# A change to a kernel

A Trainium2 kernel in raw Bass. Each change is traced through the code before it is run; then its result is given, and at the end why.

## The inputs

From the reference program:

~~~python
D_MODEL = 1024
BATCH = 1
SEQ = 512
DEPTH = 2
GRID_W = 64
N_FOURIER_GROUPS = 4
FOURIER_GROUP_DIM = 128
D_FOURIER = N_FOURIER_GROUPS * FOURIER_GROUP_DIM
N_Q_HEADS = 8
N_KV_HEADS = 2
HEAD_DIM = 64
D_ATTN = N_Q_HEADS * HEAD_DIM
D_KV = N_KV_HEADS * HEAD_DIM
ROPE_AXIS_DIM = HEAD_DIM // 2
ROPE_THETA = 10000.0
Q_BLOCK = 128
D_GATE = D_MODEL
SPLITS = [D_FOURIER,
          D_FOURIER + D_ATTN,
          D_FOURIER + D_ATTN + D_KV,
          D_FOURIER + D_ATTN + 2 * D_KV,
          D_FOURIER + D_ATTN + 2 * D_KV + D_GATE]
D_IN_PROJ = D_FOURIER + D_ATTN + 2 * D_KV + 2 * D_GATE
PEER_HEADS = 8
PEER_N_KEYS = 128
PEER_N_EXPERTS = PEER_N_KEYS * PEER_N_KEYS
PEER_TOPK = 16
PEER_QUERY_DIM = 256
PEER_HALF = PEER_QUERY_DIM // 2
PEER_TOKEN_BLOCK = 128
DEEPNORM_ALPHA = (2.0 * DEPTH) ** 0.25
DEEPNORM_BETA = (8.0 * DEPTH) ** -0.25
LN_EPS = 1e-5
RMS_EPS = 1e-6
kernel_name = "hybrid_fnet_gqa_peer_deepnorm_encoder"
_drawn_inputs = setup_inputs
def setup_inputs(seed: int = 0) -> dict:
    key = jax.random.key(seed)
    ks = jax.random.split(key, 20)
    nrm = jax.random.normal
    f32 = jnp.float32
    x = nrm(ks[0], (BATCH, SEQ, D_MODEL), f32)
    ln0_g = 1.0 + 0.02 * nrm(ks[1], (D_MODEL,), f32)
    ln0_b = 0.02 * nrm(ks[2], (D_MODEL,), f32)
    w_in = nrm(ks[3], (DEPTH, D_MODEL, D_IN_PROJ), f32) * D_MODEL ** -0.5
    b_gate = 0.01 * nrm(ks[4], (DEPTH, 2, D_MODEL), f32)
    q_norm_g = 1.0 + 0.02 * nrm(ks[5], (DEPTH, HEAD_DIM), f32)
    k_norm_g = 1.0 + 0.02 * nrm(ks[6], (DEPTH, HEAD_DIM), f32)
    w_branch_fourier = nrm(ks[7], (DEPTH, D_FOURIER, D_MODEL), f32) * D_FOURIER ** -0.5
    w_branch_attn = nrm(ks[8], (DEPTH, D_ATTN, D_MODEL), f32) * D_ATTN ** -0.5
    w_out = nrm(ks[9], (DEPTH, D_MODEL, D_MODEL), f32) * (DEEPNORM_BETA * D_MODEL ** -0.5)
    ln1_g = 1.0 + 0.02 * nrm(ks[10], (DEPTH, D_MODEL), f32)
    ln1_b = 0.02 * nrm(ks[11], (DEPTH, D_MODEL), f32)
    peer_w_query = nrm(ks[12], (DEPTH, D_MODEL, PEER_HEADS * PEER_QUERY_DIM), f32) * D_MODEL ** -0.5
    peer_sub_keys = nrm(ks[13], (DEPTH, PEER_HEADS, 2, PEER_N_KEYS, PEER_HALF), f32) * PEER_HALF ** -0.5
    peer_u = nrm(ks[14], (DEPTH, PEER_N_EXPERTS, D_MODEL), f32) * D_MODEL ** -0.5
    peer_v = nrm(ks[15], (DEPTH, PEER_N_EXPERTS, D_MODEL), f32) * (DEEPNORM_BETA * PEER_HEADS ** -0.5)
    ln2_g = 1.0 + 0.02 * nrm(ks[16], (DEPTH, D_MODEL), f32)
    ln2_b = 0.02 * nrm(ks[17], (DEPTH, D_MODEL), f32)
    return {"x": x, "ln0_g": ln0_g, "ln0_b": ln0_b, "w_in": w_in, "b_gate": b_gate,
            "q_norm_g": q_norm_g, "k_norm_g": k_norm_g,
            "w_branch_fourier": w_branch_fourier, "w_branch_attn": w_branch_attn,
            "w_out": w_out, "ln1_g": ln1_g, "ln1_b": ln1_b,
            "peer_w_query": peer_w_query, "peer_sub_keys": peer_sub_keys,
            "peer_u": peer_u, "peer_v": peer_v, "ln2_g": ln2_g, "ln2_b": ln2_b}
def setup_inputs(seed=0):
    import zlib
    import numpy as np
    out = dict(_drawn_inputs(seed))
    spreads = {}
    factors = {'b_gate': 8.0, 'q_norm_g': 8.0, 'k_norm_g': 8.0}
    for name, (base, spread) in spreads.items():
        noise = np.random.default_rng([zlib.crc32(name.encode()), seed]).standard_normal(out[name].shape)
        drawn = base * np.exp(spread * noise) if base else spread * noise
        out[name] = __import__('jax').numpy.asarray(drawn.astype(out[name].dtype))
    for name, factor in factors.items():
        out[name] = (out[name] * factor).astype(out[name].dtype)
    return out
~~~

## The kernel

This version passes the check below. Parts that the changes do not touch are left out, as marked.

~~~python
from contextlib import ExitStack
import concourse.bass as bass
from concourse import mybir
F32 = mybir.dt.float32
F32R = mybir.dt.float32r
F16 = mybir.dt.float16
U32 = mybir.dt.uint32
ALU = mybir.AluOpType
ACT = mybir.ActivationFunctionType
AX_X = mybir.AxisListType.X
P = 128
S, D, DEPTH = 512, 1024, 2
TB, KD = S // P, D // P
# ... lines 14 to 16 left out
NORMED = HEADS + KV_HEADS
QKV = (HEADS + 2 * KV_HEADS) * HD
RH, KEYS, TOPK = 8, 128, 16
ALPHA = (2.0 * DEPTH) ** 0.25
LN_EPS, RMS_EPS = 1e-5, 1e-6
SCALE = float(HD) ** -0.5
LOWEST = -3.0e38
GATE_SCALE = 2.0 ** 15
# ... lines 25 to 70 left out
        self.sem, self.pre, self.per = sem, pre, per
    def at(self, layer, n):
        return self.pre + layer * self.per + n
class Chain:
    def __init__(self, eng, sem, base):
        self.eng, self.sem, self.base, self.n = eng, sem, base, 0
    def mark(self, ins):
        self.n += 1
        ins.then_inc(self.sem, 1)
        return self.n
    def wait(self, n=None):
        self.eng.wait_ge(self.sem, self.base + (self.n if n is None else n))
    def link(self, ins):
        self.mark(ins)
        self.wait()
def build(nc, x, stream, keys, ln0, ln1, ln2, qk_gain, gate_bias, consts, out):
    ctx = ExitStack()
    with ctx:
        def sb(name, shape, dt=F32):
            return ctx.enter_context(nc.sbuf_tensor(name, shape, dt))
        def sem(name):
            return ctx.enter_context(nc.semaphore(name))
        def tally(name, pre, per):
            return Tally(sem(name), pre, per)
        X = sb("X", [P, TB, D])
# ... lines 96 to 101 left out
        LNP = sb("LNP", [P, 2, D])
        QKG = sb("QKG", [P, 2, HD])
        GB = sb("GB", [P, 2, KD])
        stats = sb("stats", [P, TB, 2, 6])
        mv = sb("mv", [P, TB, 2])
        rs = sb("rs", [P, 4, TB * NORMED])
# ... lines 108 to 197 left out
        bank = [ctx.enter_context(nc.psum_tensor(f"bank{i}", [P, S], F32)) for i in range(8)]
# ... lines 199 to 210 left out
        x_normed = tally("x_normed", TB, 2 * TB)
# ... lines 212 to 270 left out
        gate_in = [tally(f"gate_in{i}", 0, 16 * n) for i, n in enumerate((NG - EG + EG // 2, EG // 2))]
# ... lines 272 to 294 left out
        seven_added = tally("seven_added", 7, 7 * SG)
        scaled = tally("scaled", 0, TB)
        gate_tail = tally("gate_tail", 0, 2)
        acc_zero = tally("acc_zero", 0, 1)
        acc_step = tally("acc_step", 0, 6)
        first_halves = tally("first_halves", 0, 3)
# ... lines 301 to 306 stand in the diff
        went_on = sem("went_on")
        FILL = [("gf", m) for m in range(KD)] + [("wf", m) for m in range(KD)] + [("ga", m) for m in range(KD)]
        FILL_LEN = {"gf": KD, "wf": GROUPS, "ga": KD}
        FILL_DFT, FILL_Q, FILL_QK, FILL_FIRST, FILL_LAST, FILL_TURNED, FILL_VALUES = 10, 12, 4, 4, 4, 3, 4
        FILL_HALF = 4
        FILL_END = [sum(FILL_LEN[k] for k, _ in FILL[:i + 1]) for i in range(len(FILL))]
# ... lines 313 to 324 left out
        def by_block(tbs):
            return [(tb, h) for tb in tbs for h in range(2)]
        def by_half(tbs):
            return [(tb, h) for h in range(2) for tb in tbs]
# ... lines 329 to 349 left out
        TURN_WITHIN = {(1, 1): 2, (0, 2): 3}
# ... lines 351 to 354 left out
        def _(sp):
            flat = stream.rearrange("l n p w -> (l n) p w")
            for s in range(LANDINGS):
                for tb in (2 * s, 2 * s + 1):
                    sp.dma_start(X[:, tb, :], x[tb * P:(tb + 1) * P]).then_inc(x_in[tb], 16)
                if s == 0:
                    sp.dma_start(LNP[:], ln0.partition_broadcast(P)).then_inc(ln_in.sem, 16)
                sp.dma_start(landing[s][:], flat[s]).then_inc(landed[s], 16)
                if s == 0:
                    sp.dma_start(C[:], consts).then_inc(const_in, 16)
            def rounds(first, end, ahead):
                with sp.Fori(first, end) as r:
                    for s in range(LANDINGS):
                        sp.wait_ge(split.sem, r * (2 * LANDINGS) + 2 * (s - LANDINGS + 1 + ahead))
                        sp.dma_start(landing[s][:], flat[r * LANDINGS + s]).then_inc(landed[s], 16)
            def wide_rows(l, n):
                quarters = flat[l * NP + P_OUT + 2 * n:l * NP + P_OUT + 2 * n + 2]
                for s in range(LANDINGS):
                    sp.wait_ge(split.sem, split.at(l, 2 * (P_OUT + 2 * n + s - LANDINGS + 1)))
                    sp.dma_start(landing[s][:].rearrange("p (c w) -> p c w", c=2),
                                 quarters[:, :, s * PIECE // 2:(s + 1) * PIECE // 2].rearrange("c p w -> p c w")
                                 ).then_inc(landed[s], 16)
            def seven_pieces(l):
                def up_piece(k, s):
                    n = S_FIRST + 2 * k + s
                    sp.wait_ge(split.sem, split.at(l, 2 * (n - LANDINGS + 1)))
                    sp.dma_start(landing[s][:], flat[4 * k + (l * NP + P_UV + 4 + 2 * s)]).then_inc(landed[s], 16)
                def down_piece(k, s):
                    sp.dma_start(vraw[s][:].rearrange("p c w -> p (c w)"),
                                 flat[4 * k + (l * NP + P_UV + 5 + 2 * s)]).then_inc(v_landed[s].sem, 16)
                def plain_piece(n, s, piece):
                    sp.wait_ge(split.sem, split.at(l, 2 * (n + s - LANDINGS + 1)))
                    sp.dma_start(landing[s][:], flat[l * NP + piece]).then_inc(landed[s], 16)
# ... lines 388 to 391 left out
                for s in range(2):
                    sp.wait_ge(spilled[s].sem, spilled[s].at(l, 16 * (S // 64)))
                sp.wait_ge(gate_tail.sem, gate_tail.at(l, 2))
                for s in range(2):
                    down_piece(0, s)
                with sp.Fori(0, SG - 1) as k:
                    up_piece(k + 1, 0)
                    up_piece(k + 1, 1)
                    sp.wait_ge(v_low.sem, v_low.at(l, 7 * k + (P4 + 1)))
                    down_piece(k + 1, 0)
                    sp.wait_ge(v_low.sem, v_low.at(l, 7 * k + 7))
# ... lines 403 to 408 left out
            for l in range(DEPTH):
                fewer = l * (NS - NP)
                rounds(begin, (l * NP + P_OUT) // LANDINGS, fewer)
                for n in range(2):
                    wide_rows(l, n)
                rounds((l * NP + P_OUT + 4) // LANDINGS, (l * NP + P_VA) // LANDINGS, fewer)
# ... lines 415 to 427 stand in the diff
                return x[:, h * PIECE // 2:(h + 1) * PIECE // 2]
            def by_chunks(x, h):
                return x[:].rearrange("p (c h w) -> p h c w", c=2, h=2)[:, h]
            def low_half(s, h, halves=in_two):
                nc.gpsimd.tensor_tensor(halves(part_l[s], h), halves(landing[s], h), halves(part_h[s], h).bitcast(F32),
                                        ALU.subtract).then_inc(split.sem, 1)
            def split_round(l, r, skipped, halves=in_two, sevens=None):
                for s in range(LANDINGS):
                    pool.wait_ge(landed[s], l * (8 * NS) + (r * 16 + 16))
                    pool.wait_ge(used.sem, used.at(l, r * LANDINGS + (s - SPLITS + 1)))
                    pool.sem_inc(went_on, 1)
                    for h in range(2):
                        if sevens is not None:
                            pool.wait_ge(seven_done.sem, seven_done.at(l, sevens[s][h]))
                        nc.gpsimd.tensor_scalar(halves(part_h[s], h), halves(landing[s], h), 1.0, 0.0, ALU.mult,
                                                ALU.add).then_inc(high_part.sem, 1)
                        pool.wait_ge(high_part.sem, high_part.at(l, r * (2 * LANDINGS) + (2 * (s - skipped) + h + 1)))
                        low_half(s, h, halves)
            def first_round():
                pool.wait_ge(x_normed.sem, 2)
                for s in range(LANDINGS):
                    pool.wait_ge(landed[s], 16)
                    pool.sem_inc(went_on, 1)
# ... lines 451 to 453 left out
            def low_round(l, r):
                for s in range(LANDINGS):
                    pool.sem_inc(went_on, 1)
# ... lines 457 to 459 left out
            def seven_lows(l, k):
# ... lines 461 to 464 left out
                def down_low(i):
                    pool.wait_ge(v_high.sem, v_high.at(l, 7 * k + (i + 1)))
                    nc.gpsimd.tensor_tensor(unit(part_l, i), block_of(*UNIT_BLOCK[i]), unit(part_h, i).bitcast(F32),
                                            ALU.subtract).then_inc(v_low.sem, 1)
                def table_sum(n, lows, out, left, right):
# ... lines 470 to 472 left out
                    nc.gpsimd.tensor_tensor(block_of(*out), block_of(*left), block_of(*right),
                                            ALU.subtract).then_inc(t_added.sem, 1)
                b11, b12, b21, b22 = (0, 0), (0, 1), (1, 0), (1, 1)
                pool.sem_inc(went_on, 1)
# ... lines 477 to 489 left out
            def pieces_of(l):
# ... lines 491 to 494 left out
                for s in range(LANDINGS):
                    for h in range(2):
                        pool.sem_inc(went_on, 1)
# ... lines 498 to 505 left out
                split_round(l, S_DOWN // LANDINGS, A_PIECES + 2 * SG, in_two,
                            [[7 * SG - 7 + (P4 + 1), 7 * SG - 7 + (P7 + 1)], [7 * SG, 7 * SG]])
                with pool.Fori(S_DOWN // LANDINGS + 1, NS // LANDINGS) as r:
                    split_round(l, r, A_PIECES + 2 * SG)
            first_round()
            pieces_of(0)
# ... lines 512 to 520 stand in the diff
                act.wait_ge(root_in.sem, count)
                nc.scalar.activation(rs[:, 1, cols], rs[:, 0, cols], ACT.Sqrt).then_inc(root_out.sem, 1)
            def xt_parts(tbs, banks, at, order=by_block):
                for i, (tb, h) in enumerate(order(tbs)):
                    act.wait_ge(xt_bank.sem, at(i + 1))
                    nc.scalar.copy(XTh[:, 4 * h:4 * h + 4, tb * P:(tb + 1) * P],
# ... lines 527 to 532 stand in the diff
                    w = slice(h * PIECE // 2, (h + 1) * PIECE // 2)
                    nc.scalar.copy(part_h[s][:, w], landing[s][:, w]).then_inc(high_part.sem, 1)
            root(1, slice(0, 2))
            first_highs(0)
            xt_parts([0, 1], TURN_LOW, lambda n: n)
            first_highs(1)
            root(2, slice(2, 4))
            with act.Fori(0, DEPTH) as l:
                xt_parts([2, 3], TURN_HIGH, lambda n: xt_bank.at(l, n))
                act.wait_ge(x_normed.sem, x_normed.at(l, 0))
                act.dma_start(LNP[:], ln1[l].partition_broadcast(P)).then_inc(ln_in.sem, 16)
# ... lines 544 to 548 left out
                root(root_in.at(l, 1), slice(0, TB * HEADS))
# ... lines 550 to 572 left out
                def fill_gates(u):
                    for i, (kind, m) in enumerate(FILL):
# ... lines 575 to 577 left out
                        dst, w, done = (Gf, 0, gatef) if kind == "gf" else (Ga, 1, gatea)
                        nc.scalar.activation(dst[:, m, :], bank[6 + i % 2][:], ACT.Sigmoid,
                                             bias=GB[:, w, m:m + 1]).then_inc(done.sem, 1)
                def stack_copy(i):
                    act.wait_ge(qk_turned.sem, qk_turned.at(l, i + 1))
                    dst = stacked(i)
                    nc.scalar.copy(dst, bank[i % 6][0:dst.shape[0], :]).then_inc(qk_copied.sem, 1)
# ... lines 585 to 587 left out
                for i in range(HEADS):
                    if i == HEADS // 2:
                        root(root_in.at(l, 2), slice(TB * HEADS, TB * NORMED))
# ... lines 591 to 611 left out
                for u in range(32):
# ... lines 613 to 615 left out
                    nc.scalar.activation(prob[:, u % 2, :], bank[u % 2][:], ACT.Exp, bias=att[:, 1, u:u + 1],
                                         scale=SCALE, accum_out=att[:, 2, u:u + 1]).then_inc(exped.sem, 1)
# ... lines 618 to 645 left out
                act.wait_ge(x_normed.sem, x_normed.at(l, TB))
                act.dma_start(LNP[:], ln2[l].partition_broadcast(P)).then_inc(ln_in.sem, 16)
# ... lines 648 to 698 left out
                for tb in range(TB):
# ... lines 700 to 704 left out
                    nc.scalar.activation(wth[:, ts], bank[4 + tb][:, 2 * P:3 * P], ACT.Copy,
                                         scale=GATE_SCALE).then_inc(w_split.sem, 1)
                early_piece(E_BEFORE - 1, 0, True)
                high_ahead(0, E_BEFORE + 1)
                def gate_block(b):
                    for k in range(2):
                        act.wait_ge(spilled[k].sem, spilled[k].at(l, 16 * b))
                        for q in range(8):
                            act.wait_ge(gated.sem, gated.at(l, 16 * b + (8 * k + q + 1)))
                            dst = spill[:, k, :, 4 * q:4 * q + 4, :].rearrange("p g t j -> p t g j")
                            nc.scalar.activation(dst, bank[4 + q % 4][:].rearrange("p (t g j) -> p t g j", t=4, j=CG),
                                                 ACT.Copy, scale=1.0 / GATE_SCALE).then_inc(gate_copied.sem, 1)
# ... lines 717 to 739 left out
                def scale_rows(tbs):
                    for tb in tbs:
                        nc.scalar.activation(X[:, tb, :], X[:, tb, :], ACT.Copy, scale=ALPHA).then_inc(scaled.sem, 1)
# ... lines 743 to 770 left out
                def up_high(k, s, h, ready):
                    act.wait_ge(landed[s], l * (8 * NS) + (16 * k + (8 * S_FIRST + 16)))
                    act.wait_ge(*ready)
                    w = slice(h * PIECE // 2, (h + 1) * PIECE // 2)
# ... lines 775 to 783 left out
                def seven_group(k, par, last):
                    def multiplied(n):
                        return seven_done.sem, seven_done.at(l, 7 * k + n)
                    def added(n):
# ... lines 788 to 793 left out
                    act.wait_ge(*added(1))
# ... lines 795 to 803 left out
                    act.wait_ge(*added(4))
                    down_high(P4)
                    act.wait_ge(*multiplied(P5 + 1))
                    act.wait_ge(*added(2))
                    down_high(P7)
                    activate(k + 1, 2, None)
                    act.wait_ge(*added(3))
# ... lines 811 to 846 left out
                down_highs(1, 1, (used.sem, used.at(l, S_DOWN + 2)), 2)
                with act.Fori(1, EG // 2 - 1) as m:
                    for par in range(2):
                        down_highs(2 * m + par, par, (used.sem, used.at(l, 4 * m + (S_DOWN + 2 * par))), 2 * m + (par + 1))
                for par in range(2):
                    down_highs(EG - 2 + par, par, (used.sem, used.at(l, S_DOWN + 2 * (EG - 2 + par))), None)
# ... lines 853 to 862 stand in the diff
            def inv_root(ch, n_out, cols):
                v, r0 = rs[:, 2, cols], rs[:, 1, cols]
                a, r = rs[:, 0, cols], rs[:, 3, cols]
                nc.vector.reciprocal(a, v).then_inc(root_in.sem, 1)
                dve.wait_ge(root_out.sem, n_out)
                ch.link(nc.vector.scalar_tensor_tensor(out=a, in0=v, scalar=-0.5, in1=r0, op0=ALU.mult, op1=ALU.mult))
                ch.link(nc.vector.tensor_tensor(a, a, r0, ALU.mult))
                ch.link(nc.vector.scalar_tensor_tensor(out=r, in0=a, scalar=1.5, in1=r0, op0=ALU.add, op1=ALU.mult))
            def half_stats(ch, tb, h, rows=None):
                ch.mark(nc.vector.bn_stats(stats[:, tb, h, :], X[:, tb, h * S:(h + 1) * S] if rows is None else rows))
            def norm_root(ch, pair, n_root, n_par):
                ch.wait()
                cols = slice(2 * pair, 2 * pair + 2)
                for tb in (2 * pair, 2 * pair + 1):
                    ch.mark(nc.vector.bn_aggr(mv[:, tb, :], stats[:, tb, :, :].rearrange("p a b -> p (a b)")))
                ch.wait()
                ch.link(nc.vector.tensor_scalar(rs[:, 2, cols], mv[:, cols, 1], LN_EPS, None, ALU.add))
# ... lines 880 to 903 stand in the diff
                    xb = X[:, tb, :]
                    ch.link(nc.vector.scalar_tensor_tensor(out=xb, in0=xb, scalar=mv[:, tb, 0:1], in1=LNP[:, 0, :],
                                                           op0=ALU.subtract, op1=ALU.mult))
                    nc.vector.scalar_tensor_tensor(out=xb, in0=xb, scalar=rs[:, 3, tb:tb + 1], in1=LNP[:, 1, :],
                                                   op0=ALU.mult, op1=ALU.add).then_inc(x_normed.sem, 1)
            def low_parts(tbs, banks, at, order=by_block):
                for i, (tb, h) in enumerate(order(tbs)):
                    dve.wait_ge(xt_high.sem, at(i + 1))
                    part = XTh[:, 4 * h:4 * h + 4, tb * P:(tb + 1) * P].bitcast(F32)
                    nc.vector.tensor_tensor(XTl[:, 4 * h:4 * h + 4, tb * P:(tb + 1) * P],
                                            bank[banks[i]][:].rearrange("p (k t) -> p k t", k=4),
                                            part, ALU.subtract).then_inc(xt_low.sem, 1)
            pre = Chain(dve, dve_step, 0)
# ... lines 917 to 927 left out
            with dve.Fori(0, DEPTH) as l:
                dve.sem_clear(dve_step)
                ch = Chain(dve, dve_step, 0)
                def gained(w):
                    g4 = QKG[:, w, :].rearrange("p (r c d) -> p r c d", r=2, c=2)
                    cos_g, sin_g = tables[:, w, 0, :, :], tables[:, w, 1, :, :]
                    ch.mark(nc.vector.tensor_tensor(cos_g, cos, QKG[:, w, :].unsqueeze(1).broadcast_to([P, TB, HD]),
                                                    ALU.mult))
                    for c in range(2):
                        half = [x.rearrange("p t (r c d) -> p t r c d", r=2, c=2)[:, :, :, c, :] for x in (sin_g, sin)]
                        ch.mark(nc.vector.tensor_tensor(
                            half[0], half[1], g4[:, :, 1 - c, :].unsqueeze(1).broadcast_to([P, TB, 2, HD // 4]), ALU.mult))
                def norm_heads(a, b, first, turn, n_root):
                    n = b - a
                    part = qkv[:, :, a * HD:b * HD]
                    ch.link(nc.vector.tensor_tensor(turn[:, 0], part, part, ALU.mult))
                    cols = slice(first, first + TB * n)
                    ch.link(nc.vector.tensor_reduce(rs[:, 2, cols].rearrange("p (t h) -> p t h", t=TB),
                                                    turn[:, 0].rearrange("p t (h d) -> p t h d", d=HD), AX_X, ALU.add))
                    ch.link(nc.vector.tensor_scalar(rs[:, 2, cols], rs[:, 2, cols], 1.0 / HD, RMS_EPS, ALU.mult,
                                                    ALU.add))
                    inv_root(ch, n_root, cols)
                def rope_straight(a, b, first, w, turn):
# ... lines 951 to 954 left out
                    r = rs[:, 3, first:first + TB * n].rearrange("p (t h) -> p t h", t=TB).unsqueeze(3).broadcast_to(
                        [P, TB, n, HD])
                    ch.link(nc.vector.tensor_tensor(part, part, r, ALU.mult))
                    ch.mark(nc.vector.tensor_tensor(turn[:, 0].rearrange("p t (h d) -> p t h d", d=HD), part, cos_g,
                                                    ALU.mult))
                def rope_crossed(a, b, w, turn):
# ... lines 961 to 963 left out
                    for q in range(4):
                        ch.mark(nc.vector.tensor_tensor(
                            turn[:, 1].rearrange(quarter, q=4, d=HD // 4)[:, :, :, q, :],
                            flat.rearrange(quarter, q=4, d=HD // 4)[:, :, :, q ^ 1, :],
                            tables[:, w, 1, :, q * (HD // 4):(q + 1) * (HD // 4)].unsqueeze(2).broadcast_to(
                                [P, TB, n, HD // 4]), ALU.mult))
                def rope_sum(a, b, turn, done):
                    ch.wait()
                    nc.vector.tensor_tensor(qkv[:, :, a * HD:b * HD], turn[:, 0], turn[:, 1],
                                            ALU.add).then_inc(done.sem, 1)
# ... lines 974 to 979 left out
                nc.vector.tensor_tensor(even_odd[:, :, 1, :], xfT[:, :, 0:HALF], xfT[:, :, HALF:S], ALU.subtract)
                nc.vector.tensor_tensor(even_odd[:, :, 0, 1:HALF], xfT[:, :, 1:HALF], xfT[:, :, HALF + 1:S], ALU.add)
# ... lines 982 to 984 left out
                nc.vector.tensor_tensor(mid_l[0:1].rearrange("p g c -> p (g c)"), bank[CHAN_BANK[0]][0:1, :],
                                        mid_h[0:1].rearrange("p g c -> p (g c)").bitcast(F32),
                                        ALU.subtract).then_inc(chan_low.sem, 1)
                for g in range(GROUPS):
                    dve.wait_ge(chan_high.sem, chan_high.at(l, g + 2))
                    nc.vector.tensor_tensor(Zl[:, g, :, :].rearrange("p a c -> p (a c)"), bank[CHAN_BANK[g + 1]][:],
                                            Zh[:, g, :, :].rearrange("p a c -> p (a c)").bitcast(F32),
                                            ALU.subtract).then_inc(chan_low.sem, 1)
                rope_sum(0, HEADS, q_turn, q_roped)
                for g in range(GROUPS):
                    if g == GROUPS // 2:
                        for h in range(2):
                            dve.wait_ge(q_high.sem, q_high.at(l, h + 1))
                            nc.vector.tensor_tensor(q_split[:, 2 * h:2 * h + 2, :, 1, :],
                                                    qkv[:, 2 * h:2 * h + 2, 0:S].rearrange("p t (h d) -> p t h d", d=HD),
                                                    q_split[:, 2 * h:2 * h + 2, :, 0, :].bitcast(F32),
                                                    ALU.subtract).then_inc(q_low.sem, 1)
# ... lines 1002 to 1020 left out
                def row_max(u):
                    dve.wait_ge(scored.sem, scored.at(l, u + 1))
                    ch.link(nc.vector.tensor_reduce(att[:, 0, u:u + 1], bank[u % 2][:], AX_X, ALU.max))
                    nc.vector.tensor_scalar(att[:, 1, u:u + 1], att[:, 0, u:u + 1], -SCALE, None,
                                            ALU.mult).then_inc(max_ready.sem, 1)
                def o_rest(j):
                    dve.wait_ge(o_high.sem, o_high.at(l, j + 1))
                    nc.vector.tensor_tensor(oTl[:, j, :], bank[4 + j % 2][:], oTh[:, j, :].bitcast(F32),
                                            ALU.subtract).then_inc(o_low.sem, 1)
                def fill_products(u):
                    for i, (kind, m) in enumerate(FILL):
# ... lines 1032 to 1035 left out
                        nc.vector.tensor_tensor(Gf[:, m, :], Gf[:, m, :], bank[6 + i % 2][:],
                                                ALU.mult).then_inc(yf_gated.sem, 1)
                row_max(0)
                for u in range(32):
# ... lines 1040 to 1045 left out
                    nc.vector.tensor_scalar(prob[:, u % 2, :], prob[:, u % 2, :], attr[:, u:u + 1], None,
                                            ALU.mult).then_inc(prob_ready.sem, 1)
                    if u in Y_UNITS:
                        g = Y_UNITS.index(u)
                        dve.wait_ge(y_high.sem, y_high.at(l, g + 1))
                        nc.vector.tensor_tensor(yTl[:, g, :], yf[:, g, :], yTh[:, g, :].bitcast(F32),
                                                ALU.subtract).then_inc(y_low.sem, 1)
# ... lines 1053 to 1056 left out
                def mixed_rest(m):
                    dve.wait_ge(mixed_high.sem, mixed_high.at(l, m + 1))
                    nc.vector.tensor_tensor(XTl[:, m, :], bank[m % 4][:], XTh[:, m, :].bitcast(F32),
                                            ALU.subtract).then_inc(mixed_low.sem, 1)
                dve.wait_ge(yf_gated.sem, yf_gated.at(l, KD))
                for m in range(KD):
# ... lines 1063 to 1065 left out
                    nc.vector.tensor_tensor(mix, mix, Ga[:, m, :], ALU.mult).then_inc(ya_gated.sem, 1)
                    dve.wait_ge(ya_gated.sem, ya_gated.at(l, m + 1))
                    nc.vector.tensor_tensor(mix, mix, Gf[:, m, :], ALU.add).then_inc(mixed.sem, 1)
# ... lines 1069 to 1071 left out
                for tb in range(TB):
                    dve.wait_ge(*first_ready(l, tb))
                    xs = X[:, tb, 0:S]
                    nc.vector.scalar_tensor_tensor(out=xs, in0=xs, scalar=ALPHA, in1=bank[4 + tb][:],
                                                   op0=ALU.mult, op1=ALU.add).then_inc(resid.sem, 1)
                    dve.wait_ge(resid.sem, resid.at(l, tb + 1))
                    half_stats(ch, tb, 0)
                for pair in range(2):
                    for tb in (2 * pair, 2 * pair + 1):
                        dve.wait_ge(*rows_ready(l, 0, tb, P_OUT + 4))
                        xs = X[:, tb, S:D]
                        nc.vector.scalar_tensor_tensor(out=xs, in0=xs, scalar=ALPHA, in1=bank[tb][:],
                                                       op0=ALU.mult, op1=ALU.add).then_inc(resid.sem, 1)
# ... lines 1085 to 1089 left out
                def best(width, scores, vals, idx):
                    n0 = ch.n
                    for half in (0, 8):
                        for tb in range(TB):
                            ch.wait(ch.n - (TB - 1) if ch.n - n0 >= TB else n0)
                            ch.mark(nc.vector.max(vals(tb)[:, half:half + 8], scores(tb)))
                        for tb in range(TB):
                            ch.wait(ch.n - (TB - 1))
                            ch.mark(nc.vector.max_index(idx(tb)[:, half:half + 8], vals(tb)[:, half:half + 8],
                                                        scores(tb)))
                        if half == 0:
                            for tb in range(TB):
                                ch.wait(ch.n - (TB - 1))
                                ch.mark(nc.vector.match_replace(scores(tb), vals(tb)[:, 0:8], scores(tb), LOWEST))
                for h in range(RH):
                    dve.wait_ge(ks_copied.sem, ks_copied.at(l, h + 1))
                    dve.sem_inc(went_on, 1)
# ... lines 1107 to 1109 left out
                    ch.wait()
                    for n in (1, 2, 3, 4, 0):
                        rows, wide = (1 << n if n < 4 else 1), TOPK >> n
# ... lines 1113 to 1120 left out
                    ch.wait()
                    dve.sem_inc(went_on, 1)
                    dve.wait_ge(head_cut.sem, head_cut.at(l, h + 1))
                    dve.sem_inc(went_on, 1)
                    best(LEVELS[-1] + 1, lambda tb: cand[:, tb, :], lambda tb: sv[:, tb, h, :],
                         lambda tb: pos[:, tb, h, :])
                ch.wait()
                s3 = sv[:].rearrange("p t h k -> p (t h) k")
                ch.link(nc.vector.tensor_copy(gsum[:, 0, :].unsqueeze(2), s3[:, :, 0:1]))
                nc.vector.tensor_tensor(s3, s3, gsum[:, 0, :].unsqueeze(2).broadcast_to([P, TB * RH, TOPK]),
                                        ALU.subtract).then_inc(sv_shifted.sem, 1)
# ... lines 1132 to 1142 left out
                ch.wait()
# ... lines 1144 to 1161 left out
                ch.wait()
                ch.link(nc.vector.reciprocal(gsum[:, 2, :], gsum[:, 1, :]))
                for tb in range(TB):
                    e = route[:, tb, 2, :].rearrange("p (h k) -> p h k", h=RH)
                    rc = gsum[:, 2, tb * RH:(tb + 1) * RH].unsqueeze(2).broadcast_to([P, RH, TOPK])
                    nc.vector.tensor_tensor(e, e, rc, ALU.mult).then_inc(routed.sem, 1)
# ... lines 1168 to 1174 left out
                def hot_rows(b, first):
                    for q in range(8):
# ... lines 1177 to 1188 left out
                        nc.vector.tensor_tensor(hot2l[:, slot], hot2[:, slot], spread(wtl), ALU.mult).then_inc(hots.sem, 1)
                dve.wait_ge(w_rest.sem, w_rest.at(l, TB))
                dve.sem_inc(went_on, 1)
# ... lines 1192 to 1196 left out
                def weigh(q, par, half):
                    for c in (2 * half, 2 * half + 1):
                        nc.vector.tensor_tensor(bank[c][:], acts_in[par][:, c, :], gate[par][:, :, c],
                                                ALU.mult).then_inc(w_full.sem, 1)
                    for c in (2 * half, 2 * half + 1):
                        dve.wait_ge(w_high.sem, w_high.at(l, CG * q + (CG + c + 1)))
                        nc.vector.tensor_tensor(Wl[par][:, c, :], bank[c][:], Wh[par][:, c, :].bitcast(F32),
                                                ALU.subtract).then_inc(w_low.sem, 1)
# ... lines 1205 to 1228 left out
                def gate_chunk(a, c):
# ... lines 1230 to 1232 left out
                    nc.vector.tensor_tensor(bank[c][:], bank[c][:], gate[0][:, :, c], ALU.mult).then_inc(w_full.sem, 1)
                def gate_cross(a, par, p):
# ... lines 1235 to 1240 left out
                    nc.vector.tensor_tensor(a11, a11, gate[0][:, 0:HALF, c], ALU.mult).then_inc(w_full.sem, 1)
                    dve.wait_ge(w_full.sem, w_full.at(l, CG * a + (2 * p + 1)))
                    nc.vector.tensor_tensor(sum_of[par][:, S3, p, :], a11, a21, ALU.subtract)
                def sums(a, par, p):
# ... lines 1245 to 1248 left out
                    nc.vector.tensor_tensor(s_of(S1), s_of(S1), w1[:, HALF:S], ALU.add).then_inc(s_added.sem, 1)
                    dve.wait_ge(s_added.sem, s_added.at(l, 6 * a + (3 * p + 1)))
                    nc.vector.tensor_tensor(s_of(S2), s_of(S1), w0[:, 0:HALF], ALU.subtract).then_inc(s_added.sem, 1)
                    dve.wait_ge(s_added.sem, s_added.at(l, 6 * a + (3 * p + 2)))
                    nc.vector.tensor_tensor(s_of(S4), w1[:, 0:HALF], s_of(S2), ALU.subtract).then_inc(s_added.sem, 1)
                def raw_lows(a, par, p):
# ... lines 1255 to 1258 left out
                    nc.vector.tensor_tensor(raw_l[par][:, A12:A22 + 1, p, :], halves_of(bank[2 * p + 1][:]),
                                            raw_h[par][:, A12:A22 + 1, p, :].bitcast(F32),
                                            ALU.subtract).then_inc(s_bank.sem, 1)
                def sum_lows(a, par, p):
                    dve.wait_ge(s_high.sem, s_high.at(l, 6 * a + (3 * p + 3)))
                    nc.vector.tensor_tensor(sum_l[par][:, :, p, :], sum_of[par][:, :, p, :],
                                            sum_h[par][:, :, p, :].bitcast(F32), ALU.subtract).then_inc(s_low.sem, 1)
                def end_lows(half):
                    for c in (2 * half, 2 * half + 1):
                        dve.wait_ge(w_high.sem, w_high.at(l, c + 1))
                        nc.vector.tensor_tensor(end_l[:, c, :], bank[c][:], end_h[:, c, :].bitcast(F32),
                                                ALU.subtract).then_inc(w_low.sem, 1)
                x11, x12, x21, x22 = (X[:, 2 * t:2 * t + 2, h * S:(h + 1) * S] for t in range(2) for h in range(2))
                INTO = {P1: [x11, acc], P2: [x11], P3: [x12], P5: [x12, x22], P4: [x21], P7: [x21, x22], P6: [acc]}
                def add_seven(k, par, i):
                    dve.wait_ge(seven_added.sem, seven_added.at(l, 7 * k + i))
                    dve.wait_ge(seven_done.sem, seven_done.at(l, 7 * k + (i + 1)))
                    for j in range(2):
                        for dst in INTO[i]:
                            ins = nc.vector.tensor_tensor(dst[:, j, :], dst[:, j, :],
                                                          bank[4 + 2 * ((par + i) % 2) + j][:],
                                                          ALU.subtract if i == P4 else ALU.add)
# ... lines 1281 to 1317 left out
                def gather_seven(group, half, step):
                    dst, j = [(x12, 0), (x21, 0), (x12, 1), (x21, 1), (x22, 0), (x22, 1)][2 * step + half]
                    dve.wait_ge(seven_added.sem, seven_added.at(l, 7 * SG))
                    dve.wait_ge(y_added.sem, y_added.at(l, 4 * group + (2 * half + 1)))
                    nc.vector.tensor_tensor(dst[:, j, :], dst[:, j, :], acc[:, j, :], ALU.add).then_inc(acc_step.sem, 1)
# ... lines 1323 to 1344 left out
                def last_half(tb, h):
# ... lines 1346 to 1351 left out
                    rows = bank[2 * tb + h][:]
                    nc.vector.tensor_tensor(rows, X[:, tb, h * S:(h + 1) * S], rows, ALU.add).then_inc(y_resid.sem, 1)
                def last_stats(tb, h, n):
                    dve.wait_ge(y_resid.sem, y_resid.at(l, n))
                    half_stats(ch, tb, h, bank[2 * tb + h][:])
                for h in range(2):
                    for tb in range(2):
                        last_half(tb, h)
                        last_stats(tb, h, 2 * h + tb + 1)
                norm_root(ch, 0, root_out.at(l, 5), ln_in.at(l, 32))
# ... lines 1362 to 1370 stand in the diff
                for tb in (2, 3):
                    with dve.If_lt(dve.to_reg(l), DEPTH - 1):
                        low_parts([tb - 2], TURN_LOW[2 * tb - 4:2 * tb - 2], lambda n: xt_high.at(l, 3 * TB + 2 * tb - 4 + n))
                    last_half(tb, 1)
                    last_stats(tb, 1, tb + 5)
                norm_root(ch, 1, root_out.at(l, 6), ln_in.at(l, 32))
                steps = ch.n
                with dve.If_lt(dve.to_reg(l), DEPTH - 1):
                    normed_banks(ch, (2, 3))
# ... lines 1380 to 1387 stand in the diff
                nc.tensor.matmul(dst, sth, mvh, start=first, stop=False)
                nc.tensor.matmul(dst, sth, mvl, start=False, stop=False)
                return nc.tensor.matmul(dst, stl, mvh, start=False, stop=last)
            def turn_x(tbs, banks, normed, low=None, order=by_block):
                for i, (tb, h) in enumerate(order(tbs)):
                    if h == 0:
                        pe.wait_ge(x_normed.sem, normed(tb + 1))
                    if low is not None:
                        pe.wait_ge(xt_low.sem, low(i))
                    for k in range(4):
                        c = 4 * h + k
                        ins = nc.tensor.transpose(bank[banks[i]][:, k * P:(k + 1) * P],
                                                  X[:, tb, c * P:(c + 1) * P], ident)
                    ins.then_inc(xt_bank.sem, 1)
            pe.sem_inc(seven_done.sem, 1)
            pe.wait_ge(const_in, 16)
            turn_x([0, 1], TURN_LOW, lambda n: n)
            with pe.Fori(0, DEPTH) as l:
# ... lines 1406 to 1408 left out
                def columns(n, banks, kc, movh, movl):
                    for c, b in enumerate(banks):
                        if c % (len(banks) // 2) == 0:
                            ph, pl = piece(n, n % 2, c // (len(banks) // 2))
                        for k in range(kc):
                            w = slice((c * kc + k) * P, (c * kc + k + 1) * P)
# ... lines 1415 to 1417 left out
                for pair in range(2):
                    for n in range(2):
                        ph, pl = piece(P_Q + n, (P_Q + n) % 2)
                        for tb in (2 * pair, 2 * pair + 1):
                            pe.wait_ge(xt_low.sem, xt_low.at(l, 2 * tb + 1 + n - TB))
                            for k in range(4):
                                if k == 2:
                                    piece(P_Q + n, (P_Q + n) % 2, 1)
                                if k == 2 and (n, tb) in TURN_WITHIN:
                                    rows = TURN_WITHIN[n, tb]
                                    turn_x([rows], TURN_HIGH[2 * rows - 4:2 * rows - 2], lambda m: x_normed.at(l, m - TB))
                                kk, ts, w = 4 * n + k, slice(tb * P, (tb + 1) * P), slice(k * S, (k + 1) * S)
# ... lines 1430 to 1435 left out
                for tb in range(TB):
                    pe.wait_ge(q_copied.sem, q_copied.at(l, tb // 2 + 1))
                    for k in range(KD):
                        if k % (KD // 2) == 0:
                            ph, pl = piece(P_KV, P_KV % 2, k // (KD // 2))
                        ts, w = slice(tb * P, (tb + 1) * P), slice(k * 256, (k + 1) * 256)
# ... lines 1442 to 1459 left out
                for g in range(GROUPS):
                    pe.wait_ge(chan_low.sem, chan_low.at(l, g + 2))
                    yc, ys = bank[COS_BANK[g]][:, 0:NCOS], bank[SIN_BANK[g]][:, 0:HALF]
                    for a in range(2):
                        w = slice(a * NCOS, (a + 1) * NCOS)
                        product(yc, Zh[:, g, a, :], Zl[:, g, a, :], ph[:, w], pl[:, w], a == 0, False)
                    w = slice(T_MID, T_MID + NCOS)
                    product(yc, mid_h[0:1, g, :], mid_l[0:1, g, :], ph[0:1, w], pl[0:1, w], False, True)
                    for a in range(2):
                        w = slice(T_SIN + a * HALF, T_SIN + (a + 1) * HALF)
# ... lines 1470 to 1673 left out
                def dense_gates(b, first):
                    for q in range(16):
# ... lines 1676 to 1679 left out
                        for t in range(4):
                            dst = bank[4 + q % 4][:, t * P:(t + 1) * P]
# ... lines 1682 to 1784 left out
def shape_tables():
# ... lines 1786 to 1801 left out
    scale = 1.0 / np.sqrt(float(S * P))
    pos_dft = np.zeros((P, PIECE))
    for a in range(2):
        rows = b[a * P:(a + 1) * P]
# ... lines 1806 to 1865 left out
~~~

## The check

Each version is built for the chip and then run in the instruction-level simulator with its race detector on. The run must end, and the outputs must be finite and agree with the reference within bounds. A version can fail by a data race, a semaphore race, a deadlock, NaN or inf, wrong values, a read of memory that it has not written, or a refusal by the build. The simulator fills memory that was never written with NaN and refuses most reads of bytes that still belong to an earlier tile.

## Change 1, to the kernel above

~~~diff
--- before.py
+++ after.py
@@ -301,6 +301,7 @@
         y_resid = tally("y_resid", 0, 2 * TB)
         x_centred = sem("x_centred")
         x_scaled = sem("x_scaled")
+        x_last = sem("x_last")
         x_out = sem("x_out")
         out_done = sem("out_done")
         dve_step = sem("dve_step")
@@ -415,13 +416,13 @@
                 seven_pieces(l)
                 rounds((l * NP + P_VA) // LANDINGS, (l * NP + P_UV) // LANDINGS, fewer + (S_DOWN + 4 - P_VA))
                 begin = (l + 1) * NP // LANDINGS
-            for tb in range(TB):
-                if tb < TB - 1:
-                    sp.wait_ge(x_out, tb + 1)
-                else:
-                    sp.wait_ge(x_normed.sem, x_normed.at(DEPTH - 1, TB + 1))
+            for tb, added in enumerate((1, 2, 4)):
+                sp.wait_ge(x_out, added)
                 sp.dma_start(out[tb * P:(tb + 1) * P], X[:, tb, :]).then_inc(out_done, 16)
-            sp.wait_ge(out_done, 16 * TB)
+            sp.wait_ge(x_last, 1)
+            sp.dma_start(out[3 * P:4 * P, 0:S], X[:, 3, 0:S]).then_inc(out_done, 16)
+            sp.wait_ge(out_done, 16 * (TB + 1))
+        TAIL_ROWS = [(0, slice(0, D)), (1, slice(0, D)), (2, slice(0, S)), (2, slice(S, D))]
         @block.gpsimd
         def _(pool):
             def in_two(x, h):
@@ -512,9 +513,9 @@
             with pool.Fori(1, DEPTH) as l:
                 split_round(l, 0, 0)
                 pieces_of(l)
-            for tb in range(TB - 1):
-                pool.wait_ge(x_scaled, tb + 1)
-                nc.gpsimd.tensor_tensor(X[:, tb, :], X[:, tb, :], LNP[:, 1, :], ALU.add).then_inc(x_out, 1)
+            for n, (tb, w) in enumerate(TAIL_ROWS):
+                pool.wait_ge(x_scaled, n + 1)
+                nc.gpsimd.tensor_tensor(X[:, tb, w], X[:, tb, w], LNP[:, 1, w], ALU.add).then_inc(x_out, 1)
         @block.scalar
         def _(act):
             def root(count, cols):
@@ -527,6 +528,9 @@
                                    bank[banks[i]][:].rearrange("p (k t) -> p k t", k=4)).then_inc(xt_high.sem, 1)
             for k in range(2):
                 act.sem_inc(spilled[k].sem, 16)
+            def scaled_rows(tb, w, n_centred):
+                act.wait_ge(x_centred, n_centred)
+                nc.scalar.activation(X[:, tb, w], X[:, tb, w], ACT.Copy, scale=rs[:, 3, tb:tb + 1]).then_inc(x_scaled, 1)
             def first_highs(s):
                 act.wait_ge(landed[s], 16)
                 for h in range(2):
@@ -853,10 +857,14 @@
                 root(root_in.at(l, 5), slice(0, 2))
                 with act.If_lt(act.to_reg(l), DEPTH - 1):
                     xt_parts([0, 1], TURN_LOW, lambda n: xt_bank.at(l, 3 * TB + n))
+                with act.If_eq(act.to_reg(l), DEPTH - 1):
+                    for tb in range(2):
+                        scaled_rows(tb, slice(0, D), 2 * tb + 2)
                 root(root_in.at(l, 6), slice(2, 4))
-            for tb in range(TB - 1):
-                act.wait_ge(x_centred, tb + 1)
-                nc.scalar.activation(X[:, tb, :], X[:, tb, :], ACT.Copy, scale=rs[:, 3, tb:tb + 1]).then_inc(x_scaled, 1)
+            for h in range(2):
+                scaled_rows(2, slice(h * S, (h + 1) * S), 4 + h + 1)
+            act.wait_ge(x_last, 2)
+            act.dma_start(out[3 * P:4 * P, S:D], X[:, 3, S:D]).then_inc(out_done, 16)
         @block.vector
         def _(dve):
             dve.sem_inc(seven_added.sem, 7)
@@ -880,24 +888,32 @@
                 inv_root(ch, n_root, cols)
                 dve.wait_ge(ln_in.sem, n_par)
                 dve.sem_inc(went_on, 1)
-            def centred(ch, tb, to_x):
-                halves = [(bank[2 * tb + h][:], slice(h * S, (h + 1) * S)) for h in range(2)]
-                for rows, w in halves:
-                    ch.mark(nc.vector.scalar_tensor_tensor(out=X[:, tb, w] if to_x else rows, in0=rows,
-                                                           scalar=mv[:, tb, 0:1], in1=LNP[:, 0, w],
-                                                           op0=ALU.subtract, op1=ALU.mult))
-                ch.wait()
-                return halves
+            def banks_of(tb):
+                return [(bank[2 * tb + h][:], slice(h * S, (h + 1) * S)) for h in range(2)]
+            def centre(dst, rows, tb, w):
+                return nc.vector.scalar_tensor_tensor(out=dst, in0=rows, scalar=mv[:, tb, 0:1], in1=LNP[:, 0, w],
+                                                      op0=ALU.subtract, op1=ALU.mult)
+            def scale_and_shift(rows, tb, w):
+                return nc.vector.scalar_tensor_tensor(out=X[:, tb, w], in0=rows, scalar=rs[:, 3, tb:tb + 1],
+                                                      in1=LNP[:, 1, w], op0=ALU.mult, op1=ALU.add)
             def normed_banks(ch, tbs):
                 for tb in tbs:
-                    for rows, w in centred(ch, tb, False):
-                        ins = nc.vector.scalar_tensor_tensor(out=X[:, tb, w], in0=rows, scalar=rs[:, 3, tb:tb + 1],
-                                                             in1=LNP[:, 1, w], op0=ALU.mult, op1=ALU.add)
+                    for rows, w in banks_of(tb):
+                        ch.mark(centre(rows, rows, tb, w))
+                    ch.wait()
+                    for rows, w in banks_of(tb):
+                        ins = scale_and_shift(rows, tb, w)
                     ins.then_inc(x_normed.sem, 1)
-            def centred_rows(ch, tbs):
+            def centred_rows(tbs):
                 for tb in tbs:
-                    centred(ch, tb, True)
-                    dve.sem_inc(x_centred, 1)
+                    for rows, w in banks_of(tb):
+                        centre(X[:, tb, w], rows, tb, w).then_inc(x_centred, 1)
+            def last_rows(ch, tb):
+                for rows, w in banks_of(tb):
+                    ch.mark(centre(rows, rows, tb, w))
+                ch.wait()
+                for rows, w in banks_of(tb):
+                    scale_and_shift(rows, tb, w).then_inc(x_last, 1)
             def layer_norm(ch, pair, n_root, n_par):
                 norm_root(ch, pair, n_root, n_par)
                 for tb in (2 * pair, 2 * pair + 1):
@@ -1362,9 +1378,9 @@
                 steps = ch.n
                 with dve.If_lt(dve.to_reg(l), DEPTH - 1):
                     normed_banks(ch, (0, 1))
-                ch.n = steps
                 with dve.If_eq(dve.to_reg(l), DEPTH - 1):
-                    centred_rows(ch, (0, 1))
+                    centred_rows((0, 1))
+                    dve.sem_inc(dve_step, ch.n - steps)
                 for tb in (2, 3):
                     last_half(tb, 0)
                     last_stats(tb, 0, tb + 3)
@@ -1380,8 +1396,8 @@
                     low_parts([2, 3], TURN_HIGH, lambda n: xt_high.at(l, 4 * TB + n))
                 ch.n = steps
                 with dve.If_eq(dve.to_reg(l), DEPTH - 1):
-                    centred_rows(ch, (2,))
-                    normed_banks(ch, (3,))
+                    centred_rows((2,))
+                    last_rows(ch, 3)
         @block.tensor
         def _(pe):
             def product(dst, sth, stl, mvh, mvl, first, last):
~~~

### Trace

1. The diff, hunk by hunk.
 - Semaphores: adds `x_last`.
 - SP tail: waits `x_out` at 1, 2, 4 for rows 0, 1, 2, then `x_last` at 1 for the left half of block 3. The final wait becomes 16*(TB+1).
 - `TAIL_ROWS`: four (tb, slice) entries.
 - Pool tail: four adds with `LNP[:, 1, w]`, waiting `x_scaled` at n+1.
 - ACT: new `scaled_rows`. It runs for tb 0 and 1 inside the layer loop under `If_eq`, and for two halves of tb 2 after the loop. ACT then issues a DMA of the right half of block 3.
 - DVE helpers: `centred` is split into `banks_of` and `centre`, and `scale_and_shift` is taken out of `normed_banks`. `centred_rows` no longer uses the chain, and `last_rows` is new.
 - DVE first branch: `ch.n = steps` is removed and `sem_inc(dve_step, ch.n - steps)` added.
 - DVE last branch: `last_rows(ch, 3)` replaces `normed_banks(ch, (3,))`.

2. Output count. SP issues three full-row DMAs plus one half, and ACT issues one half. That is 5 DMAs, 5*16 = 80. `sp.wait_ge(out_done, 16 * (TB + 1))` is 16*5 = 80. Only the full total is waited on, so mixed partial completions of DMAs from two issuers cannot meet it early. Coverage of `out`: rows 0-127, 128-255, 256-383, then rows 384-511 in columns 0:512 (SP) and 512:1024 (ACT). This is complete and disjoint.

3. `x_centred`. In the last layer, `centred_rows((0, 1))` gives one increment per half, attached to the instruction: tb0 gives 1, 2 and tb1 gives 3, 4. Later `centred_rows((2,))` gives 5, 6. ACT waits 2*0+2 = 2 for tb0, 2*1+2 = 4 for tb1, then 4+0+1 = 5 and 4+1+1 = 6. Each wait covers exactly the columns that ACT then rewrites. Only DVE increments it, and its queue is strict FIFO. In layer 0 neither engine's `If_eq` body runs, so the count stays 0.

4. `x_scaled` and `x_out`. ACT increments after tb0, tb1, tb2 left and tb2 right, giving 1..4. Pool's n = 0..3 waits 1..4 over `TAIL_ROWS` = (0, all), (1, all), (2, 0:512), (2, 512:1024), which is the same order. `x_out` reaches 1, 2, 3, 4, and SP's `enumerate((1, 2, 4))` maps tb2 to 4, both halves. Could Pool's eight cores make a later add finish before an earlier one? Each core handles its share in order, and completion joins all eight, so count 4 implies all four are done.

5. The chain on DVE, the subtlest edit. At `steps = ch.n` after `norm_root(ch, 0, ...)`, every mark up to `steps` has been waited on, because `inv_root` ends in `link`. `normed_banks(ch, (0, 1))` then traces two marks per tb, so `ch.n` = steps+4.
 - Layer 0: hardware runs those four marks, reaching steps+4.
 - Layer 1: that body is skipped. `dve.sem_inc(dve_step, ch.n - steps)` adds 4.
 Both paths agree at steps+4. The sequencer increment is not a completion signal, which the Trainium skill's PSUM page warns about. Does anything rely on it as one? No mark is pending when it fires, and the next chain wait, at the head of the second `norm_root`, comes after four `half_stats` marks. It asks for steps+8, which only all four completions can supply. The centring instructions it stands in for are not read by DVE again; ACT waits on their own `x_centred`.

6. Second branch. `steps` is taken again, `normed_banks(ch, (2, 3))` traces four marks, and `ch.n = steps` is restored before `If_eq`. In layer 1 the skipped marks do not exist in the semaphore, so `last_rows` marks steps+1 and steps+2 and waits steps+2. Both are real completions. At the loop top `sem_clear(dve_step)` follows only the layer 0 path, whose `normed_banks` marks were waited on per tb.

7. Removed wait in `centred_rows`. Do later DVE instructions clash with unfinished centring of blocks 0 and 1? Centring reads banks 0..3, `mv[:, 0:2]` and LNP, and writes X blocks 0 and 1. `last_half(2..3, h)` reads X blocks 2 and 3 and writes banks 4..7. The second `norm_root` writes `mv` rows 2 and 3 and `rs` columns 2:4. The bytes are disjoint. Earlier reads of X blocks 0 and 1 by `last_half` were closed by `dve.wait_ge(y_resid.sem, ...)`.

8. Early ACT scaling. ACT reads `rs[:, 3, 0:1]` and `rs[:, 3, 1:2]` while DVE may run the second `inv_root` on columns 2:4; these bytes too are disjoint. The statistics were linked before centring was issued, so `x_centred` carries that order to ACT. The transposes that read X for a next layer pair with ACT's `xt_parts` under `If_lt`; PE's own end-of-layer lines are left out. The earlier code already overwrote X blocks 0 and 1 from DVE at this same point in the last layer.

9. Deadlock. ACT order in layer 1: root 5, wait `x_centred` 2 and 4, root 6. DVE: `norm_root` 0 needs root 5, then centring, then blocks 2 and 3, then `norm_root` 1 needs root 6. DVE needs nothing from ACT between root 5 and the centring, so no cycle forms. ACT then waits 5 and 6, which DVE issues after root 6, then `x_last` 2, from `last_rows`. SP waits on `x_out` 4 before `x_last`, and nobody waits on SP.

10. `x_normed` loses one increment in layer 1. Its printed consumer at (DEPTH-1, TB+1) was the removed SP wait. Other printed waits reach at most `at(l, TB)` in layer 1. PE's end-of-layer waits are unseen; four unguarded ones would already have starved, since only one increment existed there.

11. Block 3. `centre(rows, rows, ...)` works in place on banks 6 and 7, two marks are waited on, then `scale_and_shift` writes X[:, 3, w] with `x_last` 1, then 2. SP takes the left half at 1, ACT the right half at 2. DVE's FIFO keeps count 1 tied to the left half.

12. Legality and names. Each `scalar_tensor_tensor` has one PSUM tensor and one SBUF tensor. Pool touches only SBUF. LNP on Pool is ordered through `ln_in`, DVE, ACT and `x_scaled`. `TAIL_ROWS` is bound before the Pool block. ACT may issue DMA, as it already does for LNP.

13. Weighing. No count or byte disagrees. The arithmetic is unchanged apart from the slicing. The riskiest new access is ACT rewriting X blocks 0 and 1 inside the last layer, closed by `act.wait_ge(x_centred, n_centred)` with 2 and 4. The most delicate count is the `dve_step` compensation, closed by the wait at steps+8. The forecast is a pass, with slight doubt left for the unseen PE tail.

Verdict before the run: it passes the check (chance of passing: 90 in 100).

### Result

The version passed the check.

## Why change 1 passed

A near version failed with a data race:

~~~text
RaceCondition: Single-core race (core 0)
READ(stats) without proper synchronization with prior op WRITE(stats) which is DVE instruction #2084, but this READ is only synchronized with DVE instructions through #2083.
Prior Instruction I-6371 : DVE BNStats wait:S[y_resid]>=R[DVE_tmp_3530] out=[dt.float32@stats_set+42:[[48, 128], [1, 6]]] in=[dt.float32@bank7_set:[[512, 128], [1, 512]]]  update:S[dve_step]++1
Current Instruction I-6374 : DVE BNStatsAggregate out=[dt.float32@mv_set+6:[[8, 128], [1, 2]]] in=[dt.float32@stats_set+36:[[48, 128], [1, 12]]]  update:S[dve_step]++1
~~~

From that version to this one:

~~~diff
--- before.py
+++ after.py
@@ -1379,8 +1379,7 @@
                 with dve.If_lt(dve.to_reg(l), DEPTH - 1):
                     normed_banks(ch, (0, 1))
-                ch.n = steps
                 with dve.If_eq(dve.to_reg(l), DEPTH - 1):
                     centred_rows((0, 1))
-                    dve.sem_inc(dve_step, 4)
+                    dve.sem_inc(dve_step, ch.n - steps)
                 for tb in (2, 3):
                     last_half(tb, 0)
~~~

The place most likely to break was the `dve_step` count after the first layer branch. `normed_banks(ch, (0, 1))` traces four marks, while the new `centred_rows((0, 1))` makes none. Leaving `ch.n` at steps+4 and adding `dve.sem_inc(dve_step, ch.n - steps)` on the last-layer path makes the semaphore and the Python count agree on both paths. Blocks 2 and 3 then add four `half_stats` marks, and `ch.wait()` in `norm_root` asks for steps+8, which needs all four.

The near version kept `ch.n = steps` and added a literal 4. The semaphore held steps+4 on either path while the count held steps, so the same wait asked only for steps+4, already met before any of the four statistics finished. Its message fits: BNStats I-6371 writes `stats` at +42 from bank7 (block 3, second half), and BNStatsAggregate I-6374 reads from +36 over 12 values. The read is ordered only through #2083, one short of #2084.

The deciding rule is chain arithmetic in the code: a wait covers its marks only if `ch.n` equals what the semaphore has received. The Trainium skill's VectorE page adds that queue order does not make a same-engine read-after-write safe. The message does not say which layer raced; the count is short in both.

On a chip. No chip run of this version is shown, and a pass in the simulator leaves that open.

The trace in hindsight. The forecast was right. Step 5 decided it: steps+4 on both paths, then a wait at steps+8 that only the four statistics can complete, the very wait that fell short in the near version.

Step 6 has one false statement, that `sem_clear(dve_step)` "follows only the layer 0 path". The clear runs at the top of both trips of `dve.Fori(0, DEPTH)`, so the first follows the `pre` chain, whose later lines are left out; the change does not touch it.

Steps 8 and 10 rested on left-out PE lines. The pass settles, for the simulator, that no unseen PE wait needed the removed `x_normed` increment and that no unordered PE read of X blocks 0 and 1 was reported.

To carry over. When one branch of a runtime If stops making semaphore marks that the other branch still makes, compare the semaphore's value with the Python-side count after both branches, then check that the next wait demands every new completion.
